# A change to a kernel

A Trainium2 kernel in Tile for eight cores. Each change is traced through the code before it is run; then its result is given, and at the end why.

## The inputs

From the reference program:

~~~python
D_MODEL = 2048
BATCH = 1
SEQ = 256
DEPTH = 2
MIX_WIDTH = D_MODEL
HEAD_DIM = 128
Q_BLOCK = 128
SB_WIDTH = MIX_WIDTH // 2
SB_HEADS = SB_WIDTH // HEAD_DIM
SC_WIDTH = MIX_WIDTH - SB_WIDTH
SC_GROUPS = SC_WIDTH // HEAD_DIM
CONV_WIDTH = 3
CHUNK = 128
SG_WIDTH = MIX_WIDTH // 2
SG_GROUP_DIM = 128
SG_GROUPS = SG_WIDTH // SG_GROUP_DIM
FOX_WIDTH = MIX_WIDTH - SG_WIDTH
FOX_HEADS = FOX_WIDTH // HEAD_DIM
IN_AB = 3 * SB_WIDTH + 3 * SC_WIDTH
IN_CD = 2 * SG_WIDTH + 3 * FOX_WIDTH + FOX_HEADS
D_FF = 5632
EPS = 1e-6
kernel_name = "hybrid_stickbreak_shortconv_chunkgmlp_fox_block"
_drawn_inputs = setup_float32
def setup_float32(seed: int = 0) -> dict:
    key = jax.random.key(0)
    ks = iter(jax.random.split(key, 32))
    f32 = jnp.float32
    def w(shape, fan_in):
        return jax.random.normal(next(ks), shape, f32) * (fan_in ** -0.5)
    def gain(n):
        return 1.0 + 0.02 * jax.random.normal(next(ks), (n,), f32)
    inp = {}
    inp["x"] = jax.random.normal(next(ks), (BATCH, SEQ, D_MODEL), f32)
    inp["l0_mix_norm_g"] = gain(D_MODEL)
    inp["l0_w_in"] = w((D_MODEL, IN_AB), D_MODEL)
    inp["l0_sc_conv_w"] = w((CONV_WIDTH, SC_WIDTH), CONV_WIDTH)
    inp["l0_w_out"] = w((MIX_WIDTH, D_MODEL), MIX_WIDTH)
    inp["l0_ffn_norm_g"] = gain(D_MODEL)
    inp["l0_ffn_up"] = w((D_MODEL, 2 * D_FF), D_MODEL)
    inp["l0_ffn_conv_w"] = w((CONV_WIDTH, 2 * D_FF), CONV_WIDTH)
    inp["l0_ffn_down"] = w((D_FF, D_MODEL), D_FF)
    inp["l1_mix_norm_g"] = gain(D_MODEL)
    inp["l1_w_in"] = w((D_MODEL, IN_CD), D_MODEL)
    inp["l1_fox_b_f"] = 1.0 + 0.5 * jax.random.normal(next(ks), (FOX_HEADS,), f32)
    inp["l1_sg_w"] = w((SG_GROUPS, CHUNK, CHUNK), CHUNK)
    inp["l1_sg_b"] = 1.0 + 0.1 * jax.random.normal(next(ks), (SG_GROUPS, CHUNK), f32)
    inp["l1_sg_norm_g"] = gain(SG_WIDTH)
    inp["l1_w_out"] = w((MIX_WIDTH, D_MODEL), MIX_WIDTH)
    inp["l1_ffn_norm_g"] = gain(D_MODEL)
    inp["l1_ffn_up"] = w((D_MODEL, 2 * D_FF), D_MODEL)
    inp["l1_ffn_conv_w"] = w((CONV_WIDTH, 2 * D_FF), CONV_WIDTH)
    inp["l1_ffn_down"] = w((D_FF, D_MODEL), D_FF)
    inp["final_norm_g"] = gain(D_MODEL)
    return inp
def setup_float32(seed=0):
    import zlib
    import numpy as np
    out = dict(_drawn_inputs(seed))
    spreads = {}
    factors = {'l0_ffn_norm_g': 4.036,
     'l1_mix_norm_g': 4.796,
     'l1_sg_norm_g': 72.167,
     'l1_ffn_norm_g': 23.494,
     'final_norm_g': 23.655,
     'l1_sg_b': 2.948,
     'l1_fox_b_f': 2.993}
    for name, (base, spread) in spreads.items():
        noise = np.random.default_rng([zlib.crc32(name.encode()), seed]).standard_normal(out[name].shape)
        drawn = base * np.exp(spread * noise) if base else spread * noise
        out[name] = __import__('jax').numpy.asarray(drawn.astype(out[name].dtype))
    for name, factor in factors.items():
        out[name] = (out[name] * factor).astype(out[name].dtype)
    return out
def setup_inputs():
    return {k: jnp.asarray(v).astype(jnp.bfloat16) for k, v in setup_float32(0).items()}
~~~

## The kernel

This version passes the check below.

~~~python
from collections import deque
import concourse.bass as bass
from concourse import mybir
BF = mybir.dt.bfloat16
F32 = mybir.dt.float32
ALU = mybir.AluOpType
ACTF = mybir.ActivationFunctionType
AX = mybir.AxisListType
RG = [list(range(8))]
CORES = ("core_a", "core_b", "hbm")
P = 128
D = 2048
EPS = 1e-6
SCALE = 128 ** -0.5
NEG = -1e30
TAB_LOG = "natural_log_exp_and_others"
TAB_GELU = "gelu_apprx_tanh_and_others"
def input_shard_spec():
    return {
        "l0_w_out": (None, CORES),
        "l0_ffn_norm_g": (CORES,),
        "l0_ffn_down": (CORES, None),
        "l1_mix_norm_g": (CORES,),
        "l1_fox_b_f": (CORES,),
        "l1_sg_w": (CORES, None, None),
        "l1_sg_b": (CORES, None),
        "l1_sg_norm_g": (CORES,),
        "l1_w_out": (None, CORES),
        "l1_ffn_norm_g": (CORES,),
        "l1_ffn_down": (CORES, None),
        "final_norm_g": (CORES,),
    }
def kernel(tc, ins, outs):
    nc = tc.nc
    from contextlib import ExitStack
    with ExitStack() as es:
        _body(tc, nc, ins, outs, es)
def _body(tc, nc, ins, outs, es):
    const = es.enter_context(tc.sbuf_pool(name="const", bufs=1))
    wp = es.enter_context(tc.sbuf_pool(name="wp", bufs=1))
    rp = es.enter_context(tc.sbuf_pool(name="rp", bufs=1))
    ap_ = es.enter_context(tc.sbuf_pool(name="ap", bufs=1))
    tp = es.enter_context(tc.sbuf_pool(name="tp", bufs=2))
    pp = es.enter_context(tc.psum_pool(name="pp", bufs=5))
    ps = es.enter_context(tc.psum_pool(name="ps", bufs=3))
    es.enter_context(tc.manual_schedule())
    mm = nc.tensor.matmul
    TR = nc.tensor.transpose
    V = nc.vector
    A = nc.scalar
    G = nc.gpsimd
    def bank(dt=F32):
        return pp.tile([P, 512 if dt == F32 else 1024], dt, name="bank", tag="bank")
    def sbank(dt=F32):
        return ps.tile([P, 512 if dt == F32 else 1024], dt, name="sbank", tag="sbank")
    x = ins["x"]
    prm0 = const.tile([16, P], BF, name="prm0")
    A.dma_start(out=prm0[:], in_=ins["l0_mix_norm_g"].rearrange("(k p) -> k p", p=P))
    xt = wp.tile([P, 2, D], BF, name="xt", tag="wd")
    nc.sync.dma_start(out=xt[:, 0, :], in_=x[0, 0:P, :])
    pid = nc.sync.partition_id()
    quad = pid % 4
    side = pid // 4
    queue = deque()
    hist = []
    SYNC = mybir.DependencyInfo(mybir.DependencyClass.Sync, mybir.DependencyReason.DATA)
    def pump(n, gate=None):
        for i in range(min(n, len(queue))):
            d = queue.popleft()()
            if gate is not None and i == 0:
                tc.add_manual_dep(d.ins, gate.ins.name, SYNC, reason="exchange first")
            if len(hist) >= 3:
                tc.add_manual_dep(d.ins, hist[-3].ins.name, SYNC, reason="bounded prefetch")
            hist.append(d)
    def wload(out, in_):
        queue.append(lambda: nc.sync.dma_start(out=out, in_=in_))
    win0 = []
    for b in range(3):
        t = wp.tile([P, 16, 256], BF, name=f"win0{b}", tag=f"win{b}")
        for kh in range(2):
            src = ins["l0_w_in"][kh * 1024:(kh + 1) * 1024, bass.ds(side * 3072 + quad * 256 + b * 1024, 256)]
            nc.sync.dma_start(out=t[:, 8 * kh:8 * kh + 8, :], in_=src.rearrange("(k p) n -> p k n", p=P))
        win0.append(t)
        if b == 0:
            nc.sync.dma_start(out=xt[:, 1, :], in_=x[0, P:2 * P, :])
    prm = const.tile([32, P], BF, name="prm")
    V.memset(prm[:], 0.0)
    def prow(r, n, src):
        nc.sync.dma_start(out=prm[r:r + n, :], in_=src)
    prow(19, 2, ins["l0_ffn_norm_g"].rearrange("(k p) -> k p", p=P))
    prow(21, 2, ins["l1_mix_norm_g"].rearrange("(k p) -> k p", p=P))
    prow(23, 2, ins["l1_ffn_norm_g"].rearrange("(k p) -> k p", p=P))
    prow(25, 2, ins["final_norm_g"].rearrange("(k p) -> k p", p=P))
    prow(27, 1, ins["l1_sg_norm_g"].rearrange("(k p) -> k p", p=P))
    for s in range(2):
        prow(3 * s, 3, ins["l0_sc_conv_w"][:, bass.ds(quad * 256 + s * P, P)])
    xown = ap_.tile([P, 2, 256], BF, name="xown")
    nc.sync.dma_start(out=xown[:], in_=x[0, :, bass.ds(pid * 256, 256)].rearrange("(h p) n -> p h n", p=P))
    cwsrc = []
    for l in range(2):
        t = const.tile([3, 2, 704], BF, name=f"cw{l}")
        w = ins[f"l{l}_ffn_conv_w"]
        for i in range(2):
            nc.sync.dma_start(out=t[:, i, :], in_=w[:, bass.ds(pid * 704 + i * 5632, 704)])
        cwsrc.append(t)
    wf = const.tile([P, 2, 8], BF, name="wf")
    with nc.allow_non_contiguous_dma(reason="eight forget-gate columns"):
        nc.sync.dma_start(out=wf[:], in_=ins["l1_w_in"][bass.ds(pid * 256, 256), 5120:5128].rearrange("(s p) n -> p s n", p=P))
    sgw = const.tile([P, P], BF, name="sgw")
    nc.sync.dma_start(out=sgw[:], in_=ins["l1_sg_w"][0, :, :])
    sgb = const.tile([P, P], BF, name="sgb")
    nc.sync.dma_start(out=sgb[:], in_=ins["l1_sg_b"][0, :].partition_broadcast(P))
    bfc = const.tile([P, 1], BF, name="bfc")
    nc.sync.dma_start(out=bfc[:], in_=ins["l1_fox_b_f"][:].partition_broadcast(P))
    def load_in1():
        tiles = [wp.tile([P, 16, 256], BF, name=f"win1{j}", tag=f"win{j}") for j in range(3)]
        res = {}
        for j, b in enumerate((1, 2, 3, 4, 0)):
            dst = tiles[j // 2][:, :, (j % 2) * P:(j % 2 + 1) * P]
            src = ins["l1_w_in"][:, bass.ds(pid * P + b * 1024, P)]
            for kh in range(2):
                wload(dst[:, 8 * kh:8 * kh + 8, :],
                      src[1024 * kh:1024 * (kh + 1), :].rearrange("(k p) n -> p k n", p=P))
            res[b] = dst
        return res
    def load_out(l):
        t = wp.tile([P, 16, 256], BF, name=f"wo{l}", tag="wo")
        for k in range(2):
            wload(t[:, 8 * k:8 * k + 8, :],
                  ins[f"l{l}_w_out"][1024 * k:1024 * (k + 1), :].rearrange("(k p) n -> p k n", p=P))
        return t
    def load_up(l):
        res = {}
        w = ins[f"l{l}_ffn_up"]
        for name, off, base, n in (("g1", 0, 0, 384), ("u1", 5632, 0, 384), ("g2", 0, 384, 320), ("u2", 5632, 384, 320)):
            t = wp.tile([P, 16, n], BF, name=f"up{l}{name}", tag=f"up{name}")
            for k in range(4):
                src = w[512 * k:512 * (k + 1), bass.ds(pid * 704 + off + base, n)]
                wload(t[:, 4 * k:4 * k + 4, :], src.rearrange("(k p) n -> p k n", p=P))
            res[name] = t
        res["t"] = wp.tile([P, 16, P], BF, name=f"up{l}t", tag="upt")
        return res
    def load_down(l):
        t = wp.tile([P, 6, D], BF, name=f"wd{l}", tag="wd")
        w = ins[f"l{l}_ffn_down"]
        for k in range(5):
            wload(t[:, k, :], w[k * P:(k + 1) * P, :])
        wload(t[0:64, 5, :], w[640:704, :])
        return t
    def cmask(name, init, fill, op, cm, pat, dt=F32):
        t = const.tile([P, P], dt, name=name)
        G.memset(t[:], init)
        G.affine_select(out=t[:], in_=t[:], compare_op=op, fill=fill, base=0,
                        pattern=[[pat, P]], channel_multiplier=cm)
        return t
    A.preload_act_table_set(TAB_LOG)
    identb = cmask("identb", 0.0, 1.0, ALU.not_equal, 1, -1, BF)
    identf = cmask("identf", 0.0, 1.0, ALU.not_equal, 1, -1)
    mhalf = const.tile([P, 1], F32, name="mhalf")
    V.memset(mhalf[:], -0.5)
    nones = const.tile([P, P], F32, name="nones")
    V.memset(nones[:], -1.0)
    ones1 = const.tile([P, 1], F32, name="ones1")
    V.memset(ones1[:], 1.0)
    vpid = V.partition_id()
    sel8 = const.tile([P, 2, 8], F32, name="sel8")
    V.memset(sel8[:], 0.0)
    V.memset(sel8[:, 0, 0:4], 1.0)
    V.memset(sel8[:, 1, 4:8], 1.0)
    sel = const.tile([P, 2], F32, name="sel")
    V.tensor_copy(out=sel[:].unsqueeze(2), in_=sel8[:, :, bass.ds(vpid, 1)])
    recv_mix = [rp.tile([P, 8, 256], BF, name=f"rmix{h}") for h in range(2)]
    recv_x = [rp.tile([P, 8, 256], BF, name=f"rx{h}") for h in range(2)]
    recv_y = [rp.tile([P, 8, 256], BF, name=f"ry{h}") for h in range(2)]
    recv_ss = [rp.tile([P, 8, 2], F32, name=f"rss{i}") for i in range(8)]
    recv_st = [rp.tile([P, 8, 2], F32, name=f"rst{h}") for h in range(2)]
    cc = es.enter_context(tc.collective(
        replica_groups=RG,
        shared_outs=[t[:] for t in recv_mix + recv_x + recv_y + recv_ss + recv_st],
        sems=26))
    sems = iter(cc.sems)
    negk = cmask("negk", 0.0, NEG, ALU.is_gt, -1, 1, BF)
    tinc = cmask("tinc", -1.0, 0.0, ALU.is_ge, 1, -1)
    def gather(dst, src, pat="R p f -> S p R f"):
        s = next(sems)
        inc = cc.remote_dma_broadcast_einops(dst, src, remote_sem=s, repeat=pat)
        cc.wait_inc(s, inc, acquire=[dst])
    def alltoall(dst, src):
        s = next(sems)
        inc = cc.remote_dma_broadcast_einops(dst, src, remote_sem=s, rearrange="R p S f -> S p R f")
        cc.wait_inc(s, inc, acquire=[dst])
    xres = ap_.tile([P, 2, 256], F32, name="xres")
    def rstd_col(ss_ap):
        col = tp.tile([P, 1], F32, name="rcol")
        V.tensor_scalar(out=col[:], in0=ss_ap, scalar1=1.0 / D, scalar2=EPS, op0=ALU.mult, op1=ALU.add)
        rc = tp.tile([P, 1], F32, name="rc")
        G.tensor_tensor(out=rc[:], in0=col[:], in1=mhalf[:], op=ALU.pow)
        return rc
    def rstd_row(rc):
        b = sbank()
        mm(b[:, 0:P], lhsT=rc[:, 0:1].to_broadcast([P, P]), rhs=identf[:], start=True, stop=True)
        rb = tp.tile([P, P], F32, name="rb")
        A.copy(out=rb[:], in_=b[:, 0:P])
        return rb
    def ss_total(ssg):
        s = tp.tile([P, 2], F32, name="sstot")
        V.tensor_reduce(out=s[:], in_=ssg[:].rearrange("p r o -> p o r"), axis=AX.X, op=ALU.add)
        return s
    ssi = iter(recv_ss)
    prmT = const.tile([P, 32], F32, name="prmT")
    gown = {("ffn", 0): 19, ("mix", 1): 21, ("ffn", 1): 23, ("fin", 0): 25}
    def send_x(h, key):
        pay = tp.tile([P, 2, P], BF, name="xpay")
        gi = gown[key]
        xs = xres[:, :, h * P:(h + 1) * P]
        for s in range(2):
            d = V.tensor_scalar(out=pay[:, s, :], in0=xres[:, s, h * P:(h + 1) * P],
                                scalar1=prmT[:, gi + s:gi + s + 1], scalar2=None, op0=ALU.mult)
        if key[0] != "fin":
            gather(recv_x[h][:], pay[:].rearrange("p s t -> p (s t)"))
        sq = tp.tile([P, 2, P], F32, name="sq")
        A.activation(out=sq[:], in_=xs, func=ACTF.Square)
        dst = next(ssi)
        def rest():
            if key[0] == "fin":
                b = sbank(BF)
                for s in range(2):
                    TR(b[:, s * P:(s + 1) * P], pay[:, s, :], identb[:])
                pay2 = tp.tile([P, 256], BF, name="xpay2")
                V.tensor_copy(out=pay2[:], in_=b[:, 0:256])
                gather(recv_x[h][:], pay2[:])
            b = sbank()
            for s in range(2):
                mm(b[:, 0:1], lhsT=sq[:, s, :], rhs=ones1[:], start=(s == 0), stop=(s == 1), skip_group_check=True)
            if key[0] == "mix":
                for s in range(2):
                    mm(b[:, 8:16], lhsT=pay[:, s, :], rhs=wf[:, s, :], start=False, stop=(s == 1), skip_group_check=True)
                ssp = tp.tile([P, 8, 2], F32, name="ssf")
                A.copy(out=ssp[:, :, 0], in_=b[:, 0:1].to_broadcast([P, 8]))
                e = A.copy(out=ssp[:, :, 1], in_=b[:, 8:16])
                alltoall(dst[:], ssp[:])
            else:
                ssp = tp.tile([P, 2], F32, name="ssp")
                e = A.copy(out=ssp[:], in_=b[:, 0:1].to_broadcast([P, 2]))
                gather(dst[:], ssp[:])
            return e
        return dst, rest, d
    ut = ap_.tile([P, 11, 258], F32, name="ut")
    g0 = const.tile([P, 16], F32, name="g0")
    b = sbank(BF)
    TR(b[:, 0:16], prm0[:], identb[0:16, 0:16])
    V.tensor_copy(out=g0[:], in_=b[:, 0:16])
    hT, rst0, rcs = [], [None] * 2, []
    def xpose(h):
        t = wp.tile([P, 16, P], BF, name=f"hT{h}", tag=f"hT{h}")
        for c in range(2):
            b = sbank(BF)
            for j in range(8):
                kb = c * 8 + j
                TR(b[:, j * P:(j + 1) * P], xt[:, h, kb * P:(kb + 1) * P], identb[:])
            if (h, c) == (0, 1):
                for j in range(8):
                    A.activation(out=t[:, 8 + j, :], in_=b[:, j * P:(j + 1) * P], func=ACTF.Copy, scale=g0[:, 8 + j:9 + j])
            else:
                V.tensor_tensor(out=t[:, c * 8:c * 8 + 8, :], in0=b[:].rearrange("p (k t) -> p k t", k=8),
                                in1=g0[:, c * 8:c * 8 + 8].unsqueeze(2).to_broadcast([P, 8, P]), op=ALU.mult)
        hT.append(t)
        junk = ut[:].rearrange("p a b -> p (a b)")[:, 0:D]
        ss = tp.tile([P, 1], F32, name="ss0")
        A.activation(out=junk, in_=xt[:, h, :], func=ACTF.Square, accum_out=ss[:])
        rcs.append(rstd_col(ss[:]))
    pqk = [bank(), bank()]
    pv = [bank(), bank()]
    def in0(h, blk, cb):
        dst = pqk[h][:, (2 * blk + cb) * P:(2 * blk + cb + 1) * P] if blk < 2 else pv[h][:, cb * P:(cb + 1) * P]
        for kb in range(16):
            mm(dst, lhsT=win0[blk][:, kb, cb * P:(cb + 1) * P], rhs=hT[h][:, kb, :],
               start=(kb == 0), stop=(kb == 15), skip_group_check=True)
    xpose(0)
    in0(0, 0, 0)
    in0(0, 0, 1)
    in0(0, 1, 0)
    xpose(1)
    rst0[0] = rstd_row(rcs[0])
    in0(0, 1, 1)
    in0(0, 2, 0)
    in0(0, 2, 1)
    rst0[1] = rstd_row(rcs[1])
    q0t, k0t, v0t, a0t, z0 = [None] * 2, [None] * 2, [None] * 2, [None] * 2, [None] * 2
    vTt, payA, rsq = [None] * 2, [None] * 2, [None] * 2
    cx = ap_.tile([P, 2, 2 + 256], F32, name="cx")
    V.memset(cx[:, :, 0:2], 0.0)
    scw = lambda s, j: prmT[:, 3 * s + j:3 * s + j + 1]
    bc2 = lambda t: t[:].unsqueeze(1).to_broadcast([P, 2, P])
    v3 = lambda ap: ap.rearrange("p (s t) -> p s t", t=P)
    def att_evac(h):
        rb = rst0[h]
        q0t[h] = tp.tile([P, 2, P], BF, name="q")
        V.scalar_tensor_tensor(out=q0t[h][:], in0=v3(pqk[h][:, 0:256]), scalar=SCALE, in1=bc2(rb), op0=ALU.mult, op1=ALU.mult)
        k0t[h] = ap_.tile([P, 2, P], BF, name=f"k0{h}")
        V.tensor_tensor(out=k0t[h][:], in0=v3(pqk[h][:, 256:512]), in1=bc2(rb), op=ALU.mult)
        vTt[h] = tp.tile([P, 2, P], BF, name="vT")
        V.tensor_tensor(out=vTt[h][:], in0=v3(pv[h][:, 0:256]), in1=bc2(rb), op=ALU.mult)
    def att_z(h):
        z = z0[h] = sbank()
        nb = h + 1
        first = True
        for hd in range(2):
            for kb in range(nb):
                sl = z[:, (hd * nb + kb) * P:(hd * nb + kb + 1) * P]
                mm(sl, lhsT=k0t[kb][:, hd, :], rhs=q0t[h][:, hd, :], start=first, stop=False, skip_group_check=True)
                first = False
            mm(sl, lhsT=identb[:], rhs=negk[:], start=False, stop=True, skip_group_check=True)
        b = sbank(BF)
        for hd in range(2):
            TR(b[:, hd * P:(hd + 1) * P], vTt[h][:, hd, :], identb[:])
        n = 256 * nb
        az = ap_.tile([P, 512], F32, name="az")
        A.activation(out=az[:, 0:n], in_=z[:, 0:n], func=ACTF.Abs)
        A.activation(out=az[:, 0:n], in_=az[:, 0:n], func=ACTF.Exp, scale=-1.0)
        A.activation(out=az[:, 0:n], in_=az[:, 0:n], func=ACTF.Ln, bias=1.0)
        v0t[h] = ap_.tile([P, 2, P], BF, name=f"v0{h}")
        A.copy(out=v0t[h][:], in_=v3(b[:, 0:256]))
        return az
    def att_sp(h, az):
        n = 256 * (h + 1)
        V.scalar_tensor_tensor(out=az[:, 0:n], in0=z0[h][:, 0:n], scalar=0.0, in1=az[:, 0:n], op0=ALU.max, op1=ALU.add)
    def att_cum(h, az):
        z = z0[h]
        nb = h + 1
        n = 256 * nb
        mm(z[:, 0:n], lhsT=tinc[:], rhs=az[:, 0:n], start=False, stop=True, skip_group_check=True)
        if h:
            for hd in range(2):
                mm(z[:, 2 * hd * P:(2 * hd + 1) * P], lhsT=nones[:], rhs=az[:, (2 * hd + 1) * P:(2 * hd + 2) * P],
                   start=False, stop=True, skip_group_check=True)
        a0t[h] = ap_.tile([P, 512], BF, name="a0")
        A.activation(out=a0t[h][:, 0:n], in_=z[:, 0:n], func=ACTF.Exp)
    def att_av(h):
        nb = h + 1
        o = sbank()
        for hd in range(2):
            for kb in range(nb):
                mm(o[:, hd * P:(hd + 1) * P], lhsT=v0t[kb][:, hd, :], rhs=a0t[h][:, (hd * nb + kb) * P:(hd * nb + kb + 1) * P],
                   start=(kb == 0), stop=(kb == nb - 1), skip_group_check=True)
        payA[h] = ap_.tile([P, 2, P], F32, name="payA")
        A.activation(out=payA[h][:], in_=v3(o[:, 0:256]), func=ACTF.Copy, scale=sel[:, 0:1])
    cvy = [None, None]
    def conv_in(h):
        T = h * P
        rb2 = tp.tile([P, P], F32, name="rb2")
        V.tensor_tensor(out=rb2[:], in0=rst0[h][:], in1=rst0[h][:], op=ALU.mult)
        cxs = cx[:, :, 2 + T:2 + T + P]
        V.tensor_tensor(out=cxs, in0=v3(pv[h][:, 0:256]), in1=bc2(rb2), op=ALU.mult)
        V.tensor_tensor(out=cxs, in0=v3(pqk[h][:, 256:512]), in1=cxs, op=ALU.mult)
        y = cvy[h] = tp.tile([P, 2, P], F32, name="yc")
        for s in range(2):
            A.activation(out=y[:, s, :], in_=cx[:, s, T:T + P], func=ACTF.Copy, scale=scw(s, 0))
    def conv_mid(h):
        T = h * P
        y = cvy[h]
        for s in range(2):
            for j in (1, 2):
                V.scalar_tensor_tensor(out=y[:, s, :], in0=cx[:, s, T + j:T + j + P], scalar=scw(s, j), in1=y[:, s, :], op0=ALU.mult, op1=ALU.add)
        gb = tp.tile([P, 2, P], F32, name="gb")
        V.scalar_tensor_tensor(out=gb[:], in0=v3(pqk[h][:, 0:256]), scalar=sel[:, 1:2], in1=bc2(rst0[h]), op0=ALU.mult, op1=ALU.mult)
        V.tensor_tensor(out=y[:], in0=y[:], in1=gb[:], op=ALU.mult)
    def mix_send(h):
        pay = tp.tile([P, 2, P], BF, name="mpay")
        d = V.tensor_tensor(out=pay[:], in0=cvy[h][:], in1=payA[h][:], op=ALU.add)
        gather(recv_mix[h][:], pay[:].rearrange("p s t -> p (s t)"))
        return d
    def load_params():
        b = sbank(BF)
        TR(b[:, 0:32], prm[:], identb[0:32, 0:32])
        V.tensor_copy(out=prmT[:], in_=b[:, 0:32])
        b = sbank(BF)
        for h in range(2):
            for s in range(2):
                TR(b[:, (s * 2 + h) * P:(s * 2 + h + 1) * P], xown[:, h, s * P:(s + 1) * P], identb[:])
        V.tensor_copy(out=xres[:], in_=b[:, 0:512].rearrange("p (s t) -> p s t", s=2))
    def convw(l):
        t = cwsrc[l]
        b = sbank(BF)
        for i in range(2):
            for j in range(5):
                TR(b[:, (2 * j + i) * 4:(2 * j + i) * 4 + 3], t[:, i, j * P:(j + 1) * P], identb[0:3, 0:3])
            TR(b[64 * i:64 * i + 64, 40:43], t[:, i, 640:704], identb[0:3, 0:3])
        o = const.tile([P, 44], F32, name=f"cwT{l}")
        V.tensor_copy(out=o[:].rearrange("p (i c) -> p i c", c=4)[:, :, 0:3],
                      in_=b[:, 0:44].rearrange("p (i c) -> p i c", c=4)[:, :, 0:3])
        return o
    wo0 = load_out(0)
    up0 = load_up(0)
    wdn0 = load_down(0)
    pump(6)
    att_evac(0)
    in0(1, 0, 0)
    az0 = att_z(0)
    load_params()
    in0(1, 0, 1)
    conv_in(0)
    in0(1, 1, 0)
    att_sp(0, az0)
    att_cum(0, az0)
    in0(1, 1, 1)
    att_av(0)
    conv_mid(0)
    pump(3, mix_send(0))
    in0(1, 2, 0)
    in0(1, 2, 1)
    att_evac(1)
    az1 = att_z(1)
    conv_in(1)
    cw0 = convw(0)
    cw1 = convw(1)
    att_sp(1, az1)
    def outproj(h, wo, kmap):
        b = sbank()
        for kb in range(16):
            R, s = kmap(kb)
            for cb in range(2):
                mm(b[:, cb * P:(cb + 1) * P], lhsT=wo[:, kb, cb * P:(cb + 1) * P],
                   rhs=recv_mix[h][:, R, s * P:(s + 1) * P],
                   start=(kb == 0 and cb == 0), stop=(kb == 15), skip_group_check=True)
        xs = xres[:, :, h * P:(h + 1) * P]
        V.tensor_tensor(out=xs, in0=b[:, 0:256].rearrange("p (s t) -> p s t", s=2), in1=xs, op=ALU.add)
    km0 = lambda kb: (kb // 2, kb % 2)
    km1 = lambda kb: (kb % 8, kb // 8)
    acts = []
    for h in range(2):
        t = ap_.tile([P, 6, P], BF, name=f"act{h}")
        acts.append(t)
    G.memset(acts[0][64:128, 5, :], 0.0)
    G.memset(acts[1][64:128, 5, :], 0.0)
    rbs = {}
    def up_mm(h, bk, w, cw, ssg=None, hooks={}):
        rhs = lambda kb: recv_x[h][:, kb // 2, (kb % 2) * P:(kb % 2 + 1) * P]
        def lhs(i, kb):
            if i == 10:
                return w["t"][:, kb, :]
            n = "gu"[i % 2]
            j = i // 2
            if j < 3:
                return w[n + "1"][:, kb, j * P:(j + 1) * P]
            return w[n + "2"][:, kb, (j - 3) * P:(j - 2) * P]
        blocks = list(range(4 * bk, min(4 * bk + 4, 11)))
        nb = len(blocks)
        b = bank()
        for j, i in enumerate(blocks):
            for kb in range(16):
                mm(b[:, j * P:(j + 1) * P], lhsT=lhs(i, kb), rhs=rhs(kb), start=(kb == 0), stop=(kb == 15))
            if j in hooks:
                hooks[j]()
        if bk == 0:
            rbs[h] = rstd_row(rstd_col(ss_total(ssg)[:, 0:1]))
        return [h, bk, b, blocks, cw]
    def up_ev1(st):
        h, bk, b, blocks, cw = st
        T = h * P
        nb = len(blocks)
        V.tensor_tensor(out=ut[:, 4 * bk:4 * bk + nb, 2 + T:2 + T + P],
                        in0=b[:, 0:nb * P].rearrange("p (j t) -> p j t", j=nb),
                        in1=rbs[h][:].unsqueeze(1).to_broadcast([P, nb, P]), op=ALU.mult)
        c = tp.tile([P, 4, P], F32, name="cv")
        st.append(c)
        for j, i in enumerate(blocks):
            A.activation(out=c[:, j, :], in_=ut[:, i, T:T + P], func=ACTF.Copy, scale=cw[:, 4 * i:4 * i + 1])
    def up_ev2(st):
        h, bk, b, blocks, cw, c = st
        T = h * P
        for j, i in enumerate(blocks):
            for tap in (1, 2):
                V.scalar_tensor_tensor(out=c[:, j, :], in0=ut[:, i, T + tap:T + tap + P],
                                       scalar=cw[:, 4 * i + tap:4 * i + tap + 1], in1=c[:, j, :],
                                       op0=ALU.mult, op1=ALU.add)
        sg = tp.tile([P, 2, P], F32, name="sg")
        def gate(th, g, u, out):
            A.activation(out=th, in_=g, func=ACTF.Tanh, scale=0.5)
            V.scalar_tensor_tensor(out=th, in0=th, scalar=1.0, in1=g, op0=ALU.add, op1=ALU.mult)
            V.scalar_tensor_tensor(out=out, in0=th, scalar=0.5, in1=u, op0=ALU.mult, op1=ALU.mult)
        if bk < 2:
            cv = c[:].rearrange("p (a b) t -> p a b t", b=2)
            gate(sg[:], cv[:, :, 0, :], cv[:, :, 1, :], acts[h][:, 2 * bk:2 * bk + 2, :])
        else:
            ct = tp.tile([64, P], F32, name="ct")
            A.copy(out=ct[:], in_=c[64:128, 2, :])
            gate(sg[:, 0, :], c[:, 0, :], c[:, 1, :], acts[h][:, 4, :])
            gate(sg[0:64, 1, :], c[0:64, 2, :], ct[:], acts[h][0:64, 5, :])
    def up_ev(st):
        up_ev1(st)
        up_ev2(st)
    def tail_copy(w):
        V.tensor_copy(out=w["t"][:, :, 0:64], in_=w["g2"][:, :, 256:320])
        V.tensor_copy(out=w["t"][:, :, 64:128], in_=w["u2"][:, :, 256:320])
    ysend = [wp.tile([P, 8, 256], BF, name=f"ys{h}", tag=f"hT{h}") for h in range(2)]
    def down_init():
        return {}
    def down(h, wd, units, bs):
        for bk, k0, k1 in units:
            if bk not in bs:
                bs[bk] = bank()
            b = bs[bk]
            for j in range(4):
                nb = 4 * bk + j
                for kk in range(k0, k1):
                    mm(b[:, j * P:(j + 1) * P], lhsT=wd[:, kk, nb * P:(nb + 1) * P], rhs=acts[h][:, kk, :],
                       start=(kk == 0 and j == 0), stop=(kk == 5), skip_group_check=True)
            if k1 == 6:
                dst = ysend[h][:, 2 * bk:2 * bk + 2, :]
                src = b[:].rearrange("p (r f) -> p r f", r=2)
                if bk % 2 == 0:
                    e = V.tensor_copy(out=dst, in_=src)
                else:
                    e = A.copy(out=dst, in_=src)
        return e if units[-1][2] == 6 else None
    def ysum(h):
        b = sbank()
        for r in range(8):
            mm(b[:, 0:256], lhsT=identb[:], rhs=recv_y[h][:, r, :], start=(r == 0), stop=(r == 7))
        xs = xres[:, :, h * P:(h + 1) * P]
        V.tensor_tensor(out=xs, in0=b[:, 0:256].rearrange("p (s t) -> p s t", s=2), in1=xs, op=ALU.add)
    G.memset(wdn0[64:128, 5, :], 0.0)
    G.memset(ut[:, :, 0:2], 0.0)
    negq = cmask("negq", 0.0, NEG, ALU.is_ge, 1, -1, BF)
    tgt = cmask("tgt", 1.0, 0.0, ALU.is_gt, 1, -1)
    tle = cmask("tle", -1.0, 0.0, ALU.is_ge, -1, 1)
    wmask = cmask("wmask", 1.0, 0.0, ALU.is_ge, -1, 1)
    win1 = {}
    k1, vv1, lf1 = [None, None], [None, None], [None, None]
    wsT = const.tile([P, P], BF, name="wsT")
    sgg = prmT[:, 27:28]
    m1 = [dict(), dict()]
    def wst():
        b = sbank(BF)
        TR(b[:, 0:P], sgw[:], identb[:])
        V.tensor_tensor(out=wsT[:], in0=b[:, 0:P], in1=wmask[:], op=ALU.mult)
    def in1(h, ssg, ups):
        d = m1[h]
        bv, bu, b3 = bank(), bank(), bank()
        xk = lambda kb: recv_x[h][:, kb // 2, (kb % 2) * P:(kb % 2 + 1) * P]
        def tokmajor(dst, blk):
            for kb in range(16):
                mm(dst, lhsT=xk(kb), rhs=win1[blk][:, kb, :], start=(kb == 0), stop=(kb == 15), skip_group_check=True)
        def featmajor(dst, blk):
            for kb in range(16):
                mm(dst, lhsT=win1[blk][:, kb, :], rhs=xk(kb), start=(kb == 0), stop=(kb == 15), skip_group_check=True)
        tokmajor(bv[:, 0:P], 1)
        featmajor(b3[:, 0:P], 2)
        tot = ss_total(ssg)
        rc = rstd_col(tot[:, 0:1])
        rb = rstd_row(rc)
        featmajor(b3[:, P:256], 3)
        tokmajor(b3[:, 256:384], 4)
        up_ev1(ups)
        gv = ap_.tile([P, P], F32, name=f"gv{h}")
        stt = tp.tile([P, 2], F32, name="stt")
        A.activation(out=gv[:], in_=bv[:, 0:P], func=ACTF.Gelu_apprx_tanh, scale=rc[:], accum_out=stt[:, 0:1])
        junk = tp.tile([P, P], F32, name="junk2")
        A.activation(out=junk[:], in_=gv[:], func=ACTF.Square, accum_out=stt[:, 1:2])
        gather(recv_st[h][:], stt[:])
        f = tp.tile([P, 1], F32, name="f")
        V.scalar_tensor_tensor(out=f[:], in0=tot[:, 1:2], scalar=rc[:], in1=bfc[:], op0=ALU.mult, op1=ALU.add)
        up_ev2(ups)
        A.preload_act_table_set(TAB_LOG)
        fa = tp.tile([P, 1], F32, name="fa")
        A.activation(out=fa[:], in_=f[:], func=ACTF.Abs)
        A.activation(out=fa[:], in_=fa[:], func=ACTF.Exp, scale=-1.0)
        A.activation(out=fa[:], in_=fa[:], func=ACTF.Ln, bias=1.0)
        q = tp.tile([P, P], BF, name="q1")
        V.scalar_tensor_tensor(out=q[:], in0=b3[:, 0:P], scalar=SCALE, in1=rb[:], op0=ALU.mult, op1=ALU.mult)
        k = ap_.tile([P, P], BF, name=f"k1{h}")
        V.tensor_tensor(out=k[:], in0=b3[:, P:256], in1=rb[:], op=ALU.mult)
        lf = ap_.tile([P, 1], F32, name=f"lf{h}")
        V.scalar_tensor_tensor(out=lf[:], in0=f[:], scalar=0.0, in1=fa[:], op0=ALU.min, op1=ALU.subtract)
        vv = ap_.tile([P, P], BF, name=f"vv{h}")
        V.tensor_scalar(out=vv[:], in0=b3[:, 256:384], scalar1=rc[:], scalar2=None, op0=ALU.mult)
        k1[h], lf1[h], vv1[h] = k, lf, vv
        featmajor(bu[:, 0:P], 0)
        lg = sbank()
        for kb in range(h + 1):
            mm(lg[:, kb * P:(kb + 1) * P], lhsT=q[:], rhs=k1[kb][:], start=(kb == 0), stop=False, skip_group_check=True)
        mm(lg[:, h * P:(h + 1) * P], lhsT=identb[:], rhs=negq[:], start=False, stop=False, skip_group_check=True)
        for kb in range(h + 1):
            mm(lg[:, kb * P:(kb + 1) * P], lhsT=lf1[kb][:, 0:1].to_broadcast([P, P]), rhs=(tgt if kb == 0 else tle)[:],
               start=False, stop=True, skip_group_check=True)
        n = (h + 1) * P
        nmx = tp.tile([P, 1], F32, name="nmx")
        V.tensor_reduce(out=nmx[:], in_=lg[:, 0:n], axis=AX.X, op=ALU.max, negate=True)
        p = tp.tile([P, 256], F32, name="pexp")
        sm = tp.tile([P, 1], F32, name="sm")
        A.activation(out=p[:, 0:n], in_=lg[:, 0:n], func=ACTF.Exp, bias=nmx[:], accum_out=sm[:])
        A.preload_act_table_set(TAB_GELU)
        tot2 = tp.tile([P, 2], F32, name="tot")
        V.tensor_reduce(out=tot2[:], in_=recv_st[h][:].rearrange("p r s -> p s r"), axis=AX.X, op=ALU.add)
        V.tensor_scalar(out=tot2[:], in0=tot2[:], scalar1=1.0 / 1024, scalar2=None, op0=ALU.mult)
        var = tp.tile([P, 1], F32, name="var")
        V.tensor_tensor(out=var[:], in0=tot2[:, 0:1], in1=tot2[:, 0:1], op=ALU.mult)
        V.tensor_tensor(out=var[:], in0=tot2[:, 1:2], in1=var[:], op=ALU.subtract)
        V.tensor_scalar(out=var[:], in0=var[:], scalar1=0.0, scalar2=EPS, op0=ALU.max, op1=ALU.add)
        G.tensor_tensor(out=var[:], in0=var[:], in1=mhalf[:], op=ALU.pow)
        us = tp.tile([P, P], F32, name="us")
        V.tensor_tensor(out=us[:], in0=bu[:, 0:P], in1=rb[:], op=ALU.mult)
        gu = ap_.tile([P, P], BF, name=f"gu{h}")
        A.activation(out=gu[:], in_=us[:], func=ACTF.Gelu_apprx_tanh)
        V.reciprocal(out=sm[:], in_=sm[:])
        pb_ = tp.tile([P, 256], BF, name="pb")
        V.tensor_scalar(out=pb_[:, 0:n], in0=p[:, 0:n], scalar1=sm[:], scalar2=None, op0=ALU.mult)
        d["vn"] = vn = tp.tile([P, P], BF, name="vn")
        V.tensor_scalar(out=vn[:], in0=gv[:], scalar1=tot2[:, 0:1], scalar2=var[:], op0=ALU.subtract, op1=ALU.mult)
        d.update(pb=pb_, gu=gu)
    def mix1_a(h):
        d = m1[h]
        n = (h + 1) * P
        tb = sbank(BF)
        for kb in range(h + 1):
            TR(tb[:, kb * P:(kb + 1) * P], d["pb"][:, kb * P:(kb + 1) * P], identb[:])
        d["pT"] = pT = tp.tile([P, 256], BF, name="pT")
        A.copy(out=pT[:, 0:n], in_=tb[:, 0:n])
    def mix1_b(h):
        d = m1[h]
        o = sbank()
        for kb in range(h + 1):
            mm(o[:, 0:P], lhsT=vv1[kb][:], rhs=d["pT"][:, kb * P:(kb + 1) * P], start=(kb == 0), stop=(kb == h), skip_group_check=True)
        mm(o[:, P:256], lhsT=d["vn"][:], rhs=wsT[:], start=True, stop=True, skip_group_check=True)
        pay = tp.tile([P, 2, P], BF, name="mpay")
        A.copy(out=pay[:, 1, :], in_=o[:, 0:P])
        m2 = tp.tile([P, P], F32, name="m2")
        V.scalar_tensor_tensor(out=m2[:], in0=o[:, P:256], scalar=sgg, in1=sgb[:], op0=ALU.mult, op1=ALU.add)
        e = V.tensor_tensor(out=pay[:, 0, :], in0=m2[:], in1=d["gu"][:], op=ALU.mult)
        gather(recv_mix[h][:], pay[:].rearrange("p s t -> p (s t)"))
        return e
    def finish(h):
        s = rstd_col(ss_total(fin[h])[:, 0:1])
        o = wp.tile([P, D], BF, name=f"o{h}", tag=f"win{h}")
        V.tensor_scalar(out=o[:], in0=recv_x[h][:].rearrange("p r f -> p (r f)"), scalar1=s[:], scalar2=None, op0=ALU.mult)
        nc.sync.dma_start(out=outs[0][0, h * P:(h + 1) * P, :], in_=o[:])
    ssx, rest, pay_done = {}, {}, {}
    def out_send(h, wo, km, key):
        outproj(h, wo, km)
        ssx[h], rest[h], pay_done[h] = send_x(h, key)
    def y_send(h, key):
        ysum(h)
        ssx[h], rest[h], pay_done[h] = send_x(h, key)
    def units(k0, k1):
        return [(bk, k0, k1) for bk in range(4)]
    wst()
    out_send(0, wo0, km0, ("ffn", 0))
    pump(2, pay_done[0])
    att_cum(1, az1)
    att_av(1)
    A.preload_act_table_set(TAB_GELU)
    rest[0]()
    conv_mid(1)
    pump(5, mix_send(1))
    win1.update(load_in1())
    wo1 = load_out(1)
    st = up_mm(0, 0, up0, cw0, ssx[0])
    out_send(1, wo0, km0, ("ffn", 0))
    pump(2, pay_done[1])
    up_ev(st)
    tail_copy(up0)
    st = up_mm(0, 1, up0, cw0, hooks={0: lambda: pump(100, rest[1]())})
    up_ev(st)
    st = up_mm(0, 2, up0, cw0)
    up_ev(st)
    st = up_mm(1, 0, up0, cw0, ssx[1])
    bs = {}
    down(0, wdn0, units(0, 2) + units(2, 4), bs)
    up_ev(st)
    down(0, wdn0, units(4, 6), bs)
    alltoall(recv_y[0][:], ysend[0][:])
    up1 = load_up(1)
    wdn1 = load_down(1)
    st = up_mm(1, 1, up0, cw0)
    y_send(0, ("mix", 1))
    up_ev(st)
    st = up_mm(1, 2, up0, cw0, hooks={0: lambda: rest[0]()})
    in1(0, ssx[0], st)
    bs = {}
    down(1, wdn0, units(0, 2)[0:2], bs)
    mix1_a(0)
    down(1, wdn0, units(0, 2)[2:4], bs)
    pump(8, mix1_b(0))
    down(1, wdn0, units(2, 4), bs)
    out_send(0, wo1, km1, ("ffn", 1))
    pump(2, pay_done[0])
    down(1, wdn0, units(4, 6)[0:2], bs)
    e = rest[0]()
    down(1, wdn0, units(4, 6)[2:4], bs)
    pump(100, e)
    G.memset(wdn1[64:128, 5, :], 0.0)
    alltoall(recv_y[1][:], ysend[1][:])
    st = up_mm(0, 0, up1, cw1, ssx[0])
    y_send(1, ("mix", 1))
    up_ev(st)
    tail_copy(up1)
    st = up_mm(0, 1, up1, cw1, hooks={0: lambda: rest[1]()})
    in1(1, ssx[1], st)
    st = up_mm(0, 2, up1, cw1, hooks={0: lambda: mix1_a(1), 1: lambda: mix1_b(1)})
    up_ev(st)
    bs = {}
    down(0, wdn1, units(0, 2) + units(2, 4), bs)
    out_send(1, wo1, km1, ("ffn", 1))
    down(0, wdn1, units(4, 6)[0:2], bs)
    rest[1]()
    down(0, wdn1, units(4, 6)[2:4], bs)
    alltoall(recv_y[0][:], ysend[0][:])
    st = up_mm(1, 0, up1, cw1, ssx[1])
    y_send(0, ("fin", 0))
    up_ev(st)
    fin = [ssx[0], None]
    st = up_mm(1, 1, up1, cw1, hooks={0: lambda: rest[0]()})
    up_ev(st)
    finish(0)
    st = up_mm(1, 2, up1, cw1)
    up_ev(st)
    bs = {}
    down(1, wdn1, units(0, 2) + units(2, 4) + units(4, 6), bs)
    alltoall(recv_y[1][:], ysend[1][:])
    y_send(1, ("fin", 0))
    rest[1]()
    fin[1] = ssx[1]
    finish(1)
~~~

## The check

Each version is built for the chip and then run in the instruction-level simulator with its race detector on. The run must end, and the outputs must be finite and agree with the reference within bounds. A version can fail by a data race, a semaphore race, a deadlock, NaN or inf, wrong values, a read of memory that it has not written, or a refusal by the build. The simulator fills memory that was never written with NaN and refuses most reads of bytes that still belong to an earlier tile. Tile gives a tile its slot at its first write; tiles of one tag take their slots in the order in which the code first writes them, while other ready work may be reordered; a deadlock over slots is found when the kernel is built.

## Change 1, to the kernel above

~~~diff
--- before.py
+++ after.py
@@ -72,46 +72,48 @@
             if len(hist) >= 3:
                 tc.add_manual_dep(d.ins, hist[-3].ins.name, SYNC, reason="bounded prefetch")
             hist.append(d)
+            trickle(1)
     def wload(out, in_):
         queue.append(lambda: nc.sync.dma_start(out=out, in_=in_))
+    prm = const.tile([32, P], BF, name="prm")
+    V.memset(prm[:], 0.0)
+    xown = ap_.tile([P, 2, 256], BF, name="xown")
+    cwsrc = [const.tile([3, 2, 704], BF, name=f"cw{l}") for l in range(2)]
+    wf = const.tile([P, 2, 8], BF, name="wf")
+    sgw = const.tile([P, P], BF, name="sgw")
+    sgb = const.tile([P, P], BF, name="sgb")
+    bfc = const.tile([P, 1], BF, name="bfc")
+    small = deque()
+    def sload(out, in_):
+        small.append((out, in_))
+    def trickle(n):
+        for _ in range(min(n, len(small))):
+            out, in_ = small.popleft()
+            with nc.allow_non_contiguous_dma(reason="small parameters"):
+                nc.sync.dma_start(out=out, in_=in_)
+    for s in range(2):
+        sload(prm[3 * s:3 * s + 3, :], ins["l0_sc_conv_w"][:, bass.ds(quad * 256 + s * P, P)])
+    for r, n, k in ((19, 2, "l0_ffn_norm_g"), (21, 2, "l1_mix_norm_g"), (23, 2, "l1_ffn_norm_g"), (25, 2, "final_norm_g"), (27, 1, "l1_sg_norm_g")):
+        sload(prm[r:r + n, :], ins[k].rearrange("(k p) -> k p", p=P))
+    sload(xown[:], x[0, :, bass.ds(pid * 256, 256)].rearrange("(h p) n -> p h n", p=P))
+    for l in range(2):
+        for i in range(2):
+            sload(cwsrc[l][:, i, :], ins[f"l{l}_ffn_conv_w"][:, bass.ds(pid * 704 + i * 5632, 704)])
+    sload(sgw[:], ins["l1_sg_w"][0, :, :])
+    sload(sgb[:], ins["l1_sg_b"][0, :].partition_broadcast(P))
+    sload(bfc[:], ins["l1_fox_b_f"][:].partition_broadcast(P))
+    sload(wf[:], ins["l1_w_in"][bass.ds(pid * 256, 256), 5120:5128].rearrange("(s p) n -> p s n", p=P))
     win0 = []
     for b in range(3):
         t = wp.tile([P, 16, 256], BF, name=f"win0{b}", tag=f"win{b}")
         for kh in range(2):
             src = ins["l0_w_in"][kh * 1024:(kh + 1) * 1024, bass.ds(side * 3072 + quad * 256 + b * 1024, 256)]
             nc.sync.dma_start(out=t[:, 8 * kh:8 * kh + 8, :], in_=src.rearrange("(k p) n -> p k n", p=P))
+            if b:
+                trickle(2)
         win0.append(t)
         if b == 0:
             nc.sync.dma_start(out=xt[:, 1, :], in_=x[0, P:2 * P, :])
-    prm = const.tile([32, P], BF, name="prm")
-    V.memset(prm[:], 0.0)
-    def prow(r, n, src):
-        nc.sync.dma_start(out=prm[r:r + n, :], in_=src)
-    prow(19, 2, ins["l0_ffn_norm_g"].rearrange("(k p) -> k p", p=P))
-    prow(21, 2, ins["l1_mix_norm_g"].rearrange("(k p) -> k p", p=P))
-    prow(23, 2, ins["l1_ffn_norm_g"].rearrange("(k p) -> k p", p=P))
-    prow(25, 2, ins["final_norm_g"].rearrange("(k p) -> k p", p=P))
-    prow(27, 1, ins["l1_sg_norm_g"].rearrange("(k p) -> k p", p=P))
-    for s in range(2):
-        prow(3 * s, 3, ins["l0_sc_conv_w"][:, bass.ds(quad * 256 + s * P, P)])
-    xown = ap_.tile([P, 2, 256], BF, name="xown")
-    nc.sync.dma_start(out=xown[:], in_=x[0, :, bass.ds(pid * 256, 256)].rearrange("(h p) n -> p h n", p=P))
-    cwsrc = []
-    for l in range(2):
-        t = const.tile([3, 2, 704], BF, name=f"cw{l}")
-        w = ins[f"l{l}_ffn_conv_w"]
-        for i in range(2):
-            nc.sync.dma_start(out=t[:, i, :], in_=w[:, bass.ds(pid * 704 + i * 5632, 704)])
-        cwsrc.append(t)
-    wf = const.tile([P, 2, 8], BF, name="wf")
-    with nc.allow_non_contiguous_dma(reason="eight forget-gate columns"):
-        nc.sync.dma_start(out=wf[:], in_=ins["l1_w_in"][bass.ds(pid * 256, 256), 5120:5128].rearrange("(s p) n -> p s n", p=P))
-    sgw = const.tile([P, P], BF, name="sgw")
-    nc.sync.dma_start(out=sgw[:], in_=ins["l1_sg_w"][0, :, :])
-    sgb = const.tile([P, P], BF, name="sgb")
-    nc.sync.dma_start(out=sgb[:], in_=ins["l1_sg_b"][0, :].partition_broadcast(P))
-    bfc = const.tile([P, 1], BF, name="bfc")
-    nc.sync.dma_start(out=bfc[:], in_=ins["l1_fox_b_f"][:].partition_broadcast(P))
     def load_in1():
         tiles = [wp.tile([P, 16, 256], BF, name=f"win1{j}", tag=f"win{j}") for j in range(3)]
         res = {}
@@ -393,7 +395,7 @@
     wo0 = load_out(0)
     up0 = load_up(0)
     wdn0 = load_down(0)
-    pump(6)
+    pump(8)
     att_evac(0)
     in0(1, 0, 0)
     az0 = att_z(0)
@@ -434,6 +436,8 @@
     G.memset(acts[0][64:128, 5, :], 0.0)
     G.memset(acts[1][64:128, 5, :], 0.0)
     rbs = {}
+    def prep(h, ssg):
+        rbs[h] = rstd_row(rstd_col(ss_total(ssg)[:, 0:1]))
     def up_mm(h, bk, w, cw, ssg=None, hooks={}):
         rhs = lambda kb: recv_x[h][:, kb // 2, (kb % 2) * P:(kb % 2 + 1) * P]
         def lhs(i, kb):
@@ -452,9 +456,10 @@
                 mm(b[:, j * P:(j + 1) * P], lhsT=lhs(i, kb), rhs=rhs(kb), start=(kb == 0), stop=(kb == 15))
             if j in hooks:
                 hooks[j]()
-        if bk == 0:
-            rbs[h] = rstd_row(rstd_col(ss_total(ssg)[:, 0:1]))
+        if ssg is not None:
+            prep(h, ssg)
         return [h, bk, b, blocks, cw]
+    pend = []
     def up_ev1(st):
         h, bk, b, blocks, cw = st
         T = h * P
@@ -466,27 +471,33 @@
         st.append(c)
         for j, i in enumerate(blocks):
             A.activation(out=c[:, j, :], in_=ut[:, i, T:T + P], func=ACTF.Copy, scale=cw[:, 4 * i:4 * i + 1])
+        flush()
     def up_ev2(st):
         h, bk, b, blocks, cw, c = st
         T = h * P
-        for j, i in enumerate(blocks):
-            for tap in (1, 2):
+        for tap in (1, 2):
+            for j, i in enumerate(blocks):
                 V.scalar_tensor_tensor(out=c[:, j, :], in0=ut[:, i, T + tap:T + tap + P],
                                        scalar=cw[:, 4 * i + tap:4 * i + tap + 1], in1=c[:, j, :],
                                        op0=ALU.mult, op1=ALU.add)
         sg = tp.tile([P, 2, P], F32, name="sg")
         def gate(th, g, u, out):
             A.activation(out=th, in_=g, func=ACTF.Tanh, scale=0.5)
-            V.scalar_tensor_tensor(out=th, in0=th, scalar=1.0, in1=g, op0=ALU.add, op1=ALU.mult)
-            V.scalar_tensor_tensor(out=out, in0=th, scalar=0.5, in1=u, op0=ALU.mult, op1=ALU.mult)
+            pend.append((th, g, u, out))
         if bk < 2:
             cv = c[:].rearrange("p (a b) t -> p a b t", b=2)
             gate(sg[:], cv[:, :, 0, :], cv[:, :, 1, :], acts[h][:, 2 * bk:2 * bk + 2, :])
         else:
             ct = tp.tile([64, P], F32, name="ct")
+            gate(sg[:, 0, :], c[:, 0, :], c[:, 1, :], acts[h][:, 4, :])
             A.copy(out=ct[:], in_=c[64:128, 2, :])
-            gate(sg[:, 0, :], c[:, 0, :], c[:, 1, :], acts[h][:, 4, :])
             gate(sg[0:64, 1, :], c[0:64, 2, :], ct[:], acts[h][0:64, 5, :])
+    def flush():
+        for th, g, u, out in pend:
+            V.scalar_tensor_tensor(out=th, in0=th, scalar=1.0, in1=g, op0=ALU.add, op1=ALU.mult)
+        for th, g, u, out in pend:
+            V.scalar_tensor_tensor(out=out, in0=th, scalar=0.5, in1=u, op0=ALU.mult, op1=ALU.mult)
+        pend.clear()
     def up_ev(st):
         up_ev1(st)
         up_ev2(st)
@@ -573,6 +584,7 @@
         V.tensor_tensor(out=k[:], in0=b3[:, P:256], in1=rb[:], op=ALU.mult)
         lf = ap_.tile([P, 1], F32, name=f"lf{h}")
         V.scalar_tensor_tensor(out=lf[:], in0=f[:], scalar=0.0, in1=fa[:], op0=ALU.min, op1=ALU.subtract)
+        flush()
         vv = ap_.tile([P, P], BF, name=f"vv{h}")
         V.tensor_scalar(out=vv[:], in0=b3[:, 256:384], scalar1=rc[:], scalar2=None, op0=ALU.mult)
         k1[h], lf1[h], vv1[h] = k, lf, vv
@@ -646,59 +658,65 @@
         return [(bk, k0, k1) for bk in range(4)]
     wst()
     out_send(0, wo0, km0, ("ffn", 0))
-    pump(2, pay_done[0])
+    pump(3, pay_done[0])
     att_cum(1, az1)
     att_av(1)
     A.preload_act_table_set(TAB_GELU)
     rest[0]()
     conv_mid(1)
-    pump(5, mix_send(1))
+    pump(4, mix_send(1))
     win1.update(load_in1())
     wo1 = load_out(1)
     st = up_mm(0, 0, up0, cw0, ssx[0])
     out_send(1, wo0, km0, ("ffn", 0))
-    pump(2, pay_done[1])
+    pump(1, pay_done[1])
     up_ev(st)
     tail_copy(up0)
-    st = up_mm(0, 1, up0, cw0, hooks={0: lambda: pump(100, rest[1]())})
-    up_ev(st)
-    st = up_mm(0, 2, up0, cw0)
-    up_ev(st)
-    st = up_mm(1, 0, up0, cw0, ssx[1])
+    st = up_mm(0, 1, up0, cw0, hooks={0: lambda: pump(9, rest[1]())})
+    up_ev(st)
+    st = up_mm(0, 2, up0, cw0, hooks={0: lambda: prep(1, ssx[1])})
+    up_ev(st)
+    st = up_mm(1, 0, up0, cw0)
+    up_ev1(st)
     bs = {}
     down(0, wdn0, units(0, 2) + units(2, 4), bs)
-    up_ev(st)
-    down(0, wdn0, units(4, 6), bs)
+    up_ev2(st)
+    e = down(0, wdn0, units(4, 6), bs)
     alltoall(recv_y[0][:], ysend[0][:])
     up1 = load_up(1)
     wdn1 = load_down(1)
+    pump(3, e)
     st = up_mm(1, 1, up0, cw0)
     y_send(0, ("mix", 1))
-    up_ev(st)
-    st = up_mm(1, 2, up0, cw0, hooks={0: lambda: rest[0]()})
+    pump(1, pay_done[0])
+    up_ev(st)
+    st = up_mm(1, 2, up0, cw0, hooks={0: lambda: pump(10, rest[0]())})
     in1(0, ssx[0], st)
     bs = {}
     down(1, wdn0, units(0, 2)[0:2], bs)
     mix1_a(0)
     down(1, wdn0, units(0, 2)[2:4], bs)
-    pump(8, mix1_b(0))
+    pump(2, mix1_b(0))
     down(1, wdn0, units(2, 4), bs)
     out_send(0, wo1, km1, ("ffn", 1))
-    pump(2, pay_done[0])
+    pump(1, pay_done[0])
     down(1, wdn0, units(4, 6)[0:2], bs)
     e = rest[0]()
-    down(1, wdn0, units(4, 6)[2:4], bs)
-    pump(100, e)
+    pump(1, e)
+    e = down(1, wdn0, units(4, 6)[2:4], bs)
+    alltoall(recv_y[1][:], ysend[1][:])
+    pump(3, e)
     G.memset(wdn1[64:128, 5, :], 0.0)
-    alltoall(recv_y[1][:], ysend[1][:])
     st = up_mm(0, 0, up1, cw1, ssx[0])
     y_send(1, ("mix", 1))
+    pump(1, pay_done[1])
     up_ev(st)
     tail_copy(up1)
-    st = up_mm(0, 1, up1, cw1, hooks={0: lambda: rest[1]()})
+    st = up_mm(0, 1, up1, cw1, hooks={0: lambda: pump(100, rest[1]())})
     in1(1, ssx[1], st)
     st = up_mm(0, 2, up1, cw1, hooks={0: lambda: mix1_a(1), 1: lambda: mix1_b(1)})
     up_ev(st)
+    flush()
     bs = {}
     down(0, wdn1, units(0, 2) + units(2, 4), bs)
     out_send(1, wo1, km1, ("ffn", 1))
@@ -712,9 +730,10 @@
     fin = [ssx[0], None]
     st = up_mm(1, 1, up1, cw1, hooks={0: lambda: rest[0]()})
     up_ev(st)
+    st = up_mm(1, 2, up1, cw1)
+    up_ev(st)
+    flush()
     finish(0)
-    st = up_mm(1, 2, up1, cw1)
-    up_ev(st)
     bs = {}
     down(1, wdn1, units(0, 2) + units(2, 4) + units(4, 6), bs)
     alltoall(recv_y[1][:], ysend[1][:])
~~~

### Trace

1. The hunks in order.
- Small loads: they become a `small` deque, drained by `trickle(2)` beside the `win0` loads and `trickle(1)` inside `pump`. Touches `prm`, `xown`, `cwsrc`, `wf`, `sgw`, `sgb`, `bfc`.
- `pump(6)` becomes `pump(8)`.
- `prep(h, ssg)` is split from `up_mm`. Touches tags `sstot`, `rcol`, `rc`, `rb`, `sbank`.
- `up_ev1` ends in `flush()`; `up_ev2` reorders its taps and defers the two gate operations to `pend`. Touches `sg`, `cv`, `ct`, `acts`.
- `in1` gains a `flush()` after `lf`.
- The main sequence has new pump counts and gates, an earlier `prep(1, ...)`, `down(0, wdn0, ...)` between `up_ev1` and `up_ev2`, an earlier `alltoall(recv_y[1])` and a later `finish(0)`. Touches the order of weight loads against their readers.

2. Small loads: is each one issued before its reader? The deque holds 2 conv rows, 5 gain rows, 1 `xown`, 4 `cw`, then `sgw`, `sgb`, `bfc`, `wf`: 16. `trickle(2)` runs for b=1 and b=2, two halves each, so 8 entries go out: all of `prm` and `xown`. `pump(8)` then calls `trickle(1)` eight times, draining the other 8. `load_params()`, `convw`, `wst()` and the first use of `wf` all come after `pump(8)`. The `V.memset(prm[:], 0.0)` still precedes the row loads. Every reader is covered.

3. Deferred gates: is `acts` written before `down` reads it?
- Layer 0, h=0: blocks 0 and 1 are flushed by the following `up_ev1`. Block 2 is flushed by `up_ev1(st)` of `up_mm(1, 0, ...)`, which now stands before `down(0, wdn0, units(0, 2) + ...)`.
- Layer 0, h=1: bk 0 is flushed in `up_ev(st)` of (1,1). Bk 1 is flushed by `up_ev1(ups)` in `in1(0)`, bk 2 by the new `flush()` after `lf`. `down(1, wdn0, ...)` follows.
- Layer 1, h=0: bk 1 ends in the `flush()` of `in1(1)`, bk 2 in the explicit `flush()` before `down(0, wdn1, ...)`. For h=1 an explicit `flush()` precedes `finish(0)` and `down(1, wdn1, ...)`.

All closed.

4. Slots for the delayed tiles, two per tag in `tp`. A new `cv` is written while the previous `cv` waits in `pend`: two live. The one before those was released by the flush in the previous `up_ev1`. A new `sg` comes only after that flush. `prep(1)` writes a second `rb` while `rbs[0]` is still read by `up_ev1` of (0,2): two live. The `rb` of `in1(0)` then takes the slot of `rbs[0]`, whose last reader stands earlier. No third live tile appears.

5. `prep(1, ssx[1])` sits in a hook of `up_mm(0, 2, ...)`. The gather that fills `ssx[1]` was issued by `rest[1]()` in the hook of `up_mm(0, 1, ...)`, so the producer comes first. `rbs[1]` has its first reader in `up_ev1` of (1,0), later.

6. Do the smaller pump counts still issue each weight chunk before its reader? Lengths: `load_out` 2, `load_up` 16 (g1 4, u1 4, g2 4, u2 4, in that order), `load_down` 6, `load_in1` 5×2 = 10.

Start: 24 entries.
- `pump(8)`: wo0 2, g1 4, u1 2; 16 left.
- `pump(3, mix_send(0))`: u1 2, g2 1; 13 left.
- `pump(3, pay_done[0])`: g2 3; 10 left.
- `pump(4, mix_send(1))`: u2 4; 6 left, all `wdn0`.
- `load_in1` and `load_out(1)` add 12: 18.
- `pump(1, pay_done[1])`: wd 1; 17 left. `tail_copy(up0)` finds g2 and u2 fully issued.
- `pump(9, rest[1]())`: wd 5, in1 4; 8 left (in1 6, wo1 2). `down(0, wdn0, ...)` comes after.

Layer 0 is complete for its readers.

7. Layer 1: `load_up(1)` and `load_down(1)` add 22: 30 entries, namely in1 6, wo1 2, g1 4, u1 4, g2 4, u2 4, wd 6.
- `pump(3, e)`: in1 3; 27.
- `pump(1, pay_done[0])`: in1 1; 26.
- `pump(10, rest[0]())`: in1 2, wo1 2, g1 4, u1 2; 16. `in1(0)` has all ten pieces.
- `pump(2, mix1_b(0))`: u1 2; 14.
- `pump(1, pay_done[0])`: g2 1; 13.
- `pump(1, e)`: g2 1; 12.
- `pump(3, e)`: g2 2, u2 1; 9.
- `up_mm(0, 0, up1, ...)` reads only g1 and u1: issued.
- `pump(1, pay_done[1])`: u2 1; 8 left, which are u2 2 and wd 6.

Next come `up_ev(st)` and `tail_copy(up1)`.

8. What does `tail_copy(up1)` read? `V.tensor_copy(out=w["t"][:, :, 64:128], in_=w["u2"][:, :, 256:320])` reads all 16 k-blocks. Issued u2 chunks are k=0 and k=1, which fill `t[:, 0:8, :]`. Blocks 8 to 15 come from chunks k=2 and k=3, still lambdas in `queue`. They are issued only by `pump(100, rest[1]())` in the hook of the next `up_mm(0, 1, up1, ...)`. Before the change, the `pump(100, e)` ahead of `up_mm(0, 0, up1, ...)` had drained everything.

9. Can anything order the missing loads first? The copy is traced before those two DMAs exist, so it has no producer to wait for; the later DMAs would wait for the read instead. The tag `upu2` has one slot, previously held by `up0`'s u2. Blocks 8 to 15 of the new tile therefore have no write of its own, only bytes left by the earlier tile. This holds on every schedule.

10. The remaining places. `G.memset(wdn1[64:128, 5, :], 0.0)` writes only rows that no wd load covers, after the last `down(1, wdn0, ...)`. The six wd loads go out in `pump(100, ...)`, before `down(0, wdn1, ...)`. The earlier `alltoall(recv_y[1])` still follows the final `down` units that fill `ysend[1]`. `finish(0)` follows `rest[0]()`. No competing failure there.

11. Forecast: the gates, slots and small loads hold. The pump schedule comes up two entries short at `tail_copy(up1)`, so the vector copy would read half of `up1["u2"]`'s k-blocks before any write of that tile. The run is expected to stop there on a read of bytes still belonging to the earlier tile.

Verdict before the run: it reads memory that it has not written, or goes out of bounds (chance of passing: 3 in 100).

### Result

The version read memory that it had not written, or went out of bounds.

~~~text
concourse.bass_interp.WorkerFailure: Worker process crashed during simulation: 1 (exit code 1), 2 (exit code 1), 3 (exit code 1), 4 (exit code 1), 5 (exit code 1), 6 (exit code 1), 7 (exit code 1), 8 (exit code 1)
Worker 1 raised RuntimeError: Attempt to read data for sbuf tensor up1u2_1232 (id: 129) accessed memory that's potentially conflicting with
- up0u2_384 (line 138, id: 63)
(The other workers' errors are in this exception's `raised`, and on stderr.)
~~~

## Trying a fix

Step 8 already found this: the tensor `up1u2_1232` that the message says was read is `up1["u2"]` in `tail_copy(up1)`, and `up0u2_384` is the earlier tile of tag `upu2`. Two more chunks must be issued first, so the preceding `pump(1, pay_done[1])` becomes 3.

~~~diff
--- before.py
+++ after.py
@@ -710,5 +710,5 @@
     st = up_mm(0, 0, up1, cw1, ssx[0])
     y_send(1, ("mix", 1))
-    pump(1, pay_done[1])
+    pump(3, pay_done[1])
     up_ev(st)
     tail_copy(up1)
~~~

Nine entries stand before this pump, u2 3 and wd 6. Three calls issue all remaining u2 chunks before the copy and leave only the six wd loads for `pump(100, rest[1]())`, ahead of `down(0, wdn1, ...)`. The added loads wait only for earlier loads and for old readers that already stand before them, so no cycle appears, and no tile is added. The other deferred gates and slots recount cleanly; the remaining risk is a fault hidden behind the first. Chance of passing: 92 in 100.

The patched version passed the check.

The run confirms that three calls at `pump(3, pay_done[1])` close the fault and that no second one hides behind it in the simulator; the patched version was not run on a chip. The patch cures the fault. It gives up a little of the spreading: two `u2` loads leave the last pump for this one. Moving `tail_copy(up1)` behind `up_mm(0, 1, up1, ...)`, whose hook empties the queue, is another place to mend, untested.

## Why change 1 failed

The deciding rule, from the check and the code: the bytes of a tile that a vector copy reads must be written by an instruction traced before it, since a load traced later can only wait behind the copy. Formerly `pump(100, e)` emptied the queue ahead of `up_mm(0, 0, up1, ...)`.

A chip would be harmed, by the code: `w["t"]` would carry layer-0 weights in `t[:, 8:16, 64:128]` into block 10 of layer 1, finite and wrong (not run).

The trace in hindsight. The real cause was reached, by steps 7 and 8. Recounted, the layer-0 tally (24, 16, 13, 10, 6, 18, 17, 8) and the layer-1 tally (30, 27, 26, 16, 14, 13, 12, 9, 8) hold. Step 9's single slot is borne out by the message.

The patched version keeps what steps 2 to 5 cleared, the small loads, the deferred gates and the early `prep(1, ssx[1])`, and it passed with them.

To carry over. When queued weight loads are spread over smaller pump counts, tally the queue up to the first reader of each chunk of each tile, and include copies such as `tail_copy` that read across all k-blocks of a tile before the matmuls do.
